# A change to a kernel

A Trainium2 kernel in Tile for eight cores. Each change is traced through the code before it is run; then its result is given, and at the end why.

## The inputs

From the reference program:

~~~python
D_MODEL = 1024
BATCH = 1
SEQ = 512
DEPTH = 2
N_A_LAYERS = DEPTH // 2
N_B_LAYERS = DEPTH - N_A_LAYERS
NORM_EPS = 1e-6
RWKV_HEAD = 64
RWKV_HEADS = D_MODEL // RWKV_HEAD
DECAY_LORA = max(32, int(round(1.8 * (D_MODEL ** 0.5) / 32)) * 32)
AAA_LORA = max(32, int(round(1.8 * (D_MODEL ** 0.5) / 32)) * 32)
GATE_LORA = max(32, int(round(0.6 * (D_MODEL ** 0.8) / 32)) * 32)
GN_EPS = RWKV_HEAD * 1e-5
N_SHIFT_MIX = 6
DIL_PATTERNS = ((128, 1), (512, 4), (2048, 16))
N_DIL_GROUPS = len(DIL_PATTERNS)
DIL_HEADS = 8
DIL_HEAD_DIM = 64
Q_WIDTH = N_DIL_GROUPS * DIL_HEADS * DIL_HEAD_DIM
ATTN_OUT_WIDTH = DIL_HEADS * DIL_HEAD_DIM
N_EXPERT_GROUPS = 4
EXPERTS_PER_GROUP = 4
N_EXPERTS = N_EXPERT_GROUPS * EXPERTS_PER_GROUP
TOP_K_INNER = 2
EXPERT_HIDDEN = D_MODEL // 2
kernel_name = "yoco_rwkv7_dilated_hmoe"
~~~

The reference program's inputs, by name, type and shape, before any split over the cores:

~~~text
x: bfloat16 [1, 512, 1024]
norm_mix_g: bfloat16 [2, 1024]
norm_ffn_g: bfloat16 [2, 1024]
rwkv_mu: bfloat16 [1, 6, 1024]
rwkv_w_r: bfloat16 [1, 1024, 1024]
rwkv_w_k: bfloat16 [1, 1024, 1024]
rwkv_w_v: bfloat16 [1, 1024, 1024]
rwkv_w0: bfloat16 [1, 1024]
rwkv_w1: bfloat16 [1, 1024, 64]
rwkv_w2: bfloat16 [1, 64, 1024]
rwkv_a0: bfloat16 [1, 1024]
rwkv_a1: bfloat16 [1, 1024, 64]
rwkv_a2: bfloat16 [1, 64, 1024]
rwkv_g1: bfloat16 [1, 1024, 160]
rwkv_g2: bfloat16 [1, 160, 1024]
rwkv_k_k: bfloat16 [1, 1024]
rwkv_k_a: bfloat16 [1, 1024]
rwkv_r_k: bfloat16 [1, 16, 64]
rwkv_ln_w: bfloat16 [1, 1024]
rwkv_ln_b: bfloat16 [1, 1024]
rwkv_w_o: bfloat16 [1, 1024, 1024]
kv_norm_g: bfloat16 [1024]
w_kv: bfloat16 [1024, 3072]
attn_w_q: bfloat16 [1, 1024, 1536]
attn_w_o: bfloat16 [1, 512, 1024]
moe_w_grp: bfloat16 [2, 1024, 4]
moe_b_grp: bfloat16 [2, 4]
moe_w_exp: bfloat16 [2, 1024, 16]
moe_b_exp: bfloat16 [2, 16]
moe_w_gate: bfloat16 [2, 16, 1024, 512]
moe_w_up: bfloat16 [2, 16, 1024, 512]
moe_w_down: bfloat16 [2, 16, 512, 1024]
final_norm_g: bfloat16 [1024]
~~~

## The kernel

This version passes the check below. Parts that the changes do not touch are left out, as marked.

~~~python
import numpy as np
import ml_dtypes
import concourse.bass as bass
import concourse.tile as tile
from concourse import mybir
BF = mybir.dt.bfloat16
HF = mybir.dt.float16
FR = mybir.dt.float32r
F32 = mybir.dt.float32
ALU = mybir.AluOpType
AF = mybir.ActivationFunctionType
AX = mybir.AxisListType
ds = bass.ds
GROUPS = [list(range(8))]
ALL = ("core_a", "core_b", "hbm")
CEN = 38.8
EPS = 1e-6
GN_EPS = 64 * 1e-5
def input_shard_spec():
    return {
        "rwkv_w_r": (None, None, ALL),
        "rwkv_w_k": (None, None, ALL),
# ... lines 23 to 37 left out
def _const_table():
# ... lines 39 to 43 left out
    NEG = -1e30
# ... lines 45 to 60 left out
CAP = 192
def _sel_table():
    s = np.zeros((8, 40), np.float32)
    s[1:, 36] = 1.0
    for c in range(8):
        s[c, c // 2] = 1.0
        s[c, 4 + 2 * c] = 1.0
        s[c, 20 + 2 * c + 1] = 1.0
    return s.reshape(1, 320).astype(ml_dtypes.bfloat16)
def _route_table():
    p = np.arange(64)[:, None]
    f = np.arange(128)[None, :] % 64
    t = np.zeros((128, 256 + CAP), np.float32)
    t[0:64, 0:128] = p < f
    t[0:64, 128:256] = p == f
    t[:, 256:] = np.arange(CAP)[None, :]
    return t.astype(ml_dtypes.bfloat16)
def kernel(tc: tile.TileContext, ins: dict, outs: list) -> None:
# ... lines 79 to 84 left out
    class Pinned:
        def __init__(self, eng):
            self.eng = eng
            self.last = None
        def follow(self, ins):
            cur = (nc.cur_bb, ins.ins.name)
            if self.last is not None and self.last[0] is nc.cur_bb:
                tc.add_manual_dep(ins.ins, self.last[1], mybir.DependencyInfo(
                    mybir.DependencyClass.NoSync, mybir.DependencyReason.DATA), reason="issue order")
            self.last = cur
            return ins
        def __getattr__(self, nm):
            fn = getattr(self.eng, nm)
            def call(*a, **k):
                return self.follow(fn(*a, **k))
            return call
    V, S, G, T = nc.vector, nc.scalar, nc.gpsimd, nc.tensor
    VP, SP_, GP, TP = Pinned(V), Pinned(S), Pinned(G), Pinned(T)
    def bc(ap, shape, axis):
        return ap.unsqueeze(axis).to_broadcast(shape)
    with (
        tc.tile_pool(name="cst", bufs=1) as cst,
        tc.tile_pool(name="wts", bufs=1) as wts,
        tc.tile_pool(name="xch", bufs=1) as xch,
        tc.tile_pool(name="ps", bufs=8, space=bass.MemoryType.PSUM) as pp,
    ):
        def psum(shape, dt=F32, name="ps"):
            return pp.tile(shape, dt, name=name, tag="ps")
        ct = cst.tile([128, 18, 128], BF, name="ct")
        idb = ct[:, 0, :]
        bones = ct[:, 1, :]
        idh = cst.tile([128, 128], HF, name="idh")
        vrow = cst.tile([128, 128], BF, name="vrow")
        vT = cst.tile([128, 128], F32, name="vT")
        ones = cst.tile([128, 128], BF, name="ones")
        sel = cst.tile([64, 40], BF, name="sel")
        rt = cst.tile([128, 256 + CAP], BF, name="rt")
        rbias = cst.tile([64, 2, 20], BF, name="rbias")
        rw = cst.tile([128, 2, 8, 20], BF, name="rw")
        rwf = cst.tile([128, 2, 8, 20], F32, name="rwf")
        cb = cst.tile([128, 3], F32, name="cb")
        dm = cst.tile([128, 2], F32, name="dm")
# ... lines 127 to 129 left out
        NLE = "natural_log_exp_and_others"
        S.preload_act_table_set(NLE)
        def rsq(dst, srca, scale, bias):
            S.activation(dst, srca, AF.Ln, scale=scale, bias=bias)
            S.activation(dst, dst, AF.Exp, scale=-0.5)
        hT = cst.tile([128, 8, 64], F32, name="hT")
        def warmup(n):
            w_ps = psum([128, 512])
            for _ in range(n):
                TP.matmul(w_ps[:], lhsT=idb, rhs=ct[:, 2:6, :], start=True, stop=True)
        wo = wts.tile([128, 8, 1024], BF, name="wo")
        wq = wts.tile([128, 8, 192], BF, name="wq")
        wk = wts.tile([128, 8, 192], BF, name="wk")
        wv = wts.tile([128, 8, 192], BF, name="wv")
        awo = wts.tile([64, 8, 1024], BF, name="awo")
        def moe_tiles(pool, l):
            return (
                pool.tile([128, 2, 8, 512], BF, name=f"wg{l}"),
                pool.tile([128, 2, 8, 512], BF, name=f"wu{l}"),
                pool.tile([128, 2, 4, 1024], BF, name=f"wd{l}"),
            )
        def moe_load(l, tl):
            wg, wu, wd = tl
            for e in range(2):
                nc.sync.dma_start(out=wg[:, e], in_=ins["moe_w_gate"][l, e].rearrange("(p k) f -> p k f", k=8))
                nc.sync.dma_start(out=wu[:, e], in_=ins["moe_w_up"][l, e].rearrange("(p k) f -> p k f", k=8))
            for e in range(2):
                nc.sync.dma_start(out=wd[:, e], in_=ins["moe_w_down"][l, e].rearrange("(p f) n -> p f n", f=4))
# ... lines 158 to 160 left out
        with ExitStack() as es:
            ro = es.enter_context(tc.tile_pool(name="ro", bufs=1))
            epj = ExitStack()
            rk = epj.enter_context(tc.tile_pool(name="rk", bufs=1))
            xt = [rk.tile([128, 1024], BF, name=f"x{i}", tag=f"x{i}") for i in range(4)]
            x2 = ins["x"][0]
            vl = nc.gpsimd
            xo = rk.tile([65, 1024], BF, name="xo")
# ... lines 169 to 187 left out
            for nm, n in (("k", 128), ("wa", 128), ("r", 128), ("v", 128), ("g1", 160)):
                Wt[nm] = rk.tile([128, 8, n], BF, name="Wb" + nm)
                if nm in "krv":
                    Wmt[nm] = rk.tile([128, 8, n], HF, name="Wm" + nm)
# ... lines 192 to 198 left out
            w2a2 = rk.tile([128, 128], BF, name="w2a2")
            nc.sync.dma_start(out=w2a2[0:64, :], in_=ins["rwkv_w2"][0])
            nc.sync.dma_start(out=w2a2[64:128, :], in_=ins["rwkv_a2"][0])
            g2a = rk.tile([128, 128], BF, name="g2a")
            g2b = rk.tile([32, 128], BF, name="g2b")
            nc.sync.dma_start(out=g2a[:], in_=ins["rwkv_g2"][0, 0:128, :])
            nc.sync.dma_start(out=g2b[:], in_=ins["rwkv_g2"][0, 128:160, :])
            lnw = ro.tile([128, 128], BF, name="lnw")
            lnb = ro.tile([128, 128], BF, name="lnb")
# ... lines 208 to 215 left out
            sE = rk.tile([128, 3, 64], HF, name="sE")
            E0R = rk.tile([128, 8, 3, 64], HF, name="E0R")
# ... lines 218 to 235 left out
            st = rk.tile([128, 16], F32, name="st")
            xnT = rk.tile([128, 8, 520], HF, name="xnT")
            xx = rk.tile([128, 8, 512], HF, name="xx")
            V.memset(xnT[:, :, 0:1], 0.0)
            warm = rk.tile([128, 512], BF, name="warm", tag="sq")
# ... lines 241 to 246 left out
            def wmix(eng, keys):
                for key, o, n, mi in parts:
                    if key in keys:
                        eng.tensor_tensor(Wmt[key][:, :, o:o + n], Wt[key][:, :, o:o + n],
                                          bc(vrow[:, MU + mi * 8:MU + mi * 8 + 8], [128, 8, n], 2), ALU.mult)
            def mkxx(i):
                VP.tensor_tensor(xx[:, :, i * 128:(i + 1) * 128], xnT[:, :, i * 128:(i + 1) * 128],
                                 xnT[:, :, 1 + i * 128:1 + (i + 1) * 128], ALU.subtract)
            dgs = {}
            def mkdg(i):
                dgs[i] = rk.tile([128, 128], HF, name="dg", tag="dg", bufs=4)
                VP.tensor_scalar(dgs[i][:], idh[:], st[:, 8 + i:9 + i], None, ALU.mult)
            GP.tensor_copy(vT[:, 96:101], vrow[:, 96:101])
            sc = rk.tile([128, 8], F32, name="sc")
# ... lines 261 to 268 left out
            dgo = rk.tile([65, 65], HF, name="dgo")
            xno = rk.tile([128, 8, 65], HF, name="xno")
            xxo = rk.tile([128, 8, 64], HF, name="xxo", tag="xxo")
            xmo = rk.tile([128, 3, 8, 64], HF, name="xmo", tag="E1")
            mus = vrow[:, MU:MU + 48].rearrange("p (a k) -> p a k", k=8)
            def square(src_, n, c):
                junk = rk.tile([128, 1024], BF, name="junk", tag="junk", bufs=1)
                SP_.activation(junk[0:n], src_, AF.Square, accum_out=st[0:n, c:c + 1])
                SP_.activation(st[0:n, 8 + c:9 + c], st[0:n, c:c + 1], AF.Ln, scale=1.0 / 1024, bias=cb[0:n, 0:1])
                SP_.activation(st[0:n, 8 + c:9 + c], st[0:n, 8 + c:9 + c], AF.Exp, scale=-0.5)
            def own():
                VP.tensor_tensor(st[0:1, 12:13], st[0:1, 12:13], sel[0:1, 36:37], ALU.mult)
                VP.tensor_scalar(dgo[:], idh[0:65, 0:65], st[0:65, 12:13], None, ALU.mult)
                for a in range(2):
                    tp = psum([128, 4, 65])
                    for k in range(4):
                        TP.matmul(tp[:, k, :], lhsT=xo[:].rearrange("t (p k) -> t k p", k=8)[:, 4 * a + k, :], rhs=dgo[:], start=True, stop=True)
                    ops_ = tp
                    own_ps.append(ops_)
            own_ps = []
            def own1():
                for a in range(2):
                    VP.tensor_tensor(xno[:, 4 * a:4 * a + 4, :], own_ps[a][:], bc(vT[:, NMIX + 4 * a:NMIX + 4 * a + 4], [128, 4, 65], 2), ALU.mult)
                VP.tensor_tensor(xxo[:], xno[:, :, 0:64], xno[:, :, 1:65], ALU.subtract)
            def ownmix(q, eng, mi, st_):
                if st_ == 0:
                    eng.tensor_tensor(xmo[:, q], xxo[:], bc(mus[:, mi, :], [128, 8, 64], 2), ALU.mult)
                else:
                    eng.tensor_tensor(xmo[:, q], xmo[:, q], xno[:, :, 1:65], ALU.add)
            def own2():
                op_ = psum([128, 3, 64])
                for q, o0, n, key, c0, o_ in ((0, 0, 64, "wa", 0, 0), (1, 64, 64, "wa", 64, 0), (2, 0, 128, "g1", 0, 1), (2, 0, 32, "g1", 128, 2)):
                    for k in range(8):
                        TP.matmul(op_[o0:o0 + n, o_, :], lhsT=Wt[key][:, k, c0:c0 + n], rhs=xmo[:, q, k, :], start=(k == 0), stop=(k == 7))
                SP_.activation(sE[0:64, 0, :], op_[0:64, 0, :], AF.Tanh)
                SP_.copy(sE[64:128, 0, :], op_[64:128, 0, :])
                SP_.activation(sE[:, 1, :], op_[:, 1, :], AF.Tanh, scale=0.5)
                SP_.activation(sE[0:32, 2, :], op_[0:32, 2, :], AF.Tanh, scale=0.5)
                SP_.activation(sE[:, 1:3, :], sE[:, 1:3, :], AF.Identity, scale=0.5, bias=cb[:, 2:3])
            tps_ = {}
            def tile_(i):
                tps_[i] = []
                for a in range(2):
                    tp = psum([128, 4, 128])
                    for k in range(4):
                        TP.matmul(tp[:, k, :], lhsT=xt[i][:].rearrange("t (p k) -> t k p", k=8)[:, 4 * a + k, :], rhs=dgs[i][:], start=True, stop=True)
                    tps_[i].append(tp)
            def evx(i):
                for a in range(2):
                    tp = tps_[i][a]
                    cs = slice(1 + i * 128, 1 + (i + 1) * 128)
                    if a and i >= 2:
                        for k in range(4):
                            SP_.mul(xnT[:, 4 + k, cs], tp[:, k, :], vT[:, NMIX + 4 + k:NMIX + 5 + k])
                    else:
                        VP.tensor_tensor(xnT[:, 4 * a:4 * a + 4, cs], tp[:],
                                         bc(vT[:, NMIX + 4 * a:NMIX + 4 * a + 4], [128, 4, 128], 2), ALU.mult)
            def hot(n):
                for _ in range(n):
                    TP.matmul(wps_[:], lhsT=ones[:], rhs=warm[:], start=True, stop=True)
# ... lines 329 to 362 left out
            with tc.collective(replica_groups=GROUPS, shared_outs=[E0R[:]], sems=1) as cc:
                i0 = cc.remote_dma_broadcast_einops(E0R[:].rearrange("p r a t -> p r (a t)"), sE[:].rearrange("p a t -> p (a t)"), remote_sem=cc.sems[0], repeat="R p f -> S p R f")
                cc.wait_inc(cc.sems[0], i0, acquire=[E0R[:]])
            for i in range(1, 4):
                mkxx(i)
            G.tensor_copy(vT[:, 16:32], vrow[:, 16:32])
            G.tensor_copy(vT[:, 80:96], vrow[:, 80:96])
            rkb = rk.tile([128, 2], BF, name="rkb")
# ... lines 371 to 373 left out
            def projx(ps, key, ks=range(8)):
                for k in ks:
                    TP.matmul(ps, lhsT=Wt[key][:, k, :], rhs=xnT[:, k, 1:513], start=(k == 0), stop=False)
            def projm(ps, key, ks=range(8)):
                for k in ks:
                    TP.matmul(ps, lhsT=Wmt[key][:, k, :], rhs=xx[:, k, :], start=False, stop=(k == 7))
            def rt_(name, shape=None, dt=F32):
                return rk.tile(shape or [128, 512], dt, name=name)
# ... lines 382 to 386 left out
            thz = rk.tile([128, 512], F32, name="thz", tag="thz")
            tha = rt_("tha")
            sq = rk.tile([128, 512], BF, name="sq", tag="sq")
# ... lines 390 to 401 left out
            CL = 0.5 * float(np.exp(-0.5))
            lw = rk.tile([128, 512], F32, name="lw", tag="lw")
            VP.tensor_scalar(lw[:], thz[:], -CL, -CL, ALU.mult, ALU.add)
            smask = rk.tile([128, 512], F32, name="smask", tag="smask")
            V.memset(smask[:], 1.0)
            V.memset(smask[:].rearrange("p (c t) -> p c t", c=4)[:, :, 0:1], 0.0)
            rn = rk.tile([128, 512], F32, name="rn", tag="x2")
            VP.tensor_scalar(rn[:], ssp[:], 1e-24, None, ALU.max)
            L = rk.tile([128, 512], F32, name="L", tag="thz")
            VP.tensor_tensor_scan(L[:], smask[:], lw[:], 0.0, ALU.mult, ALU.add)
            E1 = rk.tile([128, 4, 130], F32, name="E1", tag="E1")
# ... lines 413 to 415 left out
            PC = ro.tile([128, 4], F32, name="PC")
            PCc = rk.tile([128, 4], F32, name="PCc")
# ... lines 418 to 423 left out
            kkn = rk.tile([128, 512], F32, name="kkn", tag="x0")
            t1 = rk.tile([128, 512], F32, name="t1", tag="x3")
            kp = rk.tile([128, 512], F32, name="kp", tag="x1")
            av = rk.tile([128, 512], F32, name="av", tag="junk")
            bv = rk.tile([128, 512], F32, name="bv", tag="x2")
# ... lines 429 to 432 left out
            sga = rk.tile([128, 8, 64], HF, name="sga", tag="xxo")
            sgb = rk.tile([32, 8, 64], HF, name="sgb")
            GP.tensor_copy(sga[:], E0R[:, :, 1, :])
            GP.tensor_copy(sgb[:], E0R[0:32, :, 2, :])
            KR = ro.tile([128, 4, 2, 128], FR, name="KR")
            KZ = ro.tile([128, 4, 2, 128], HF, name="KZ")
            bh = ro.tile([128, 4, 128], FR, name="bh")
            kh = ro.tile([128, 4, 128], FR, name="kh")
            c4 = lambda t: t[:].rearrange("p (c t) -> p c t", c=4)
            ECEN = float(np.exp(-CEN))
# ... lines 443 to 452 left out
            bhp = ro.tile([128, 4, 128], HF, name="bhp")
            khp = ro.tile([128, 4, 128], HF, name="khp")
            dpc = ro.tile([128, 4, 64], F32, name="dpc")
# ... lines 456 to 464 left out
            def vproj_(j):
                for k in range(8):
                    TP.matmul(vps2[:, j, :], lhsT=xnT[:, k, 1 + j * 128:129 + j * 128], rhs=Wt["v"][:, k, :],
                             start=(k == 0), stop=False)
                    TP.matmul(vps2[:, j, :], lhsT=xx[:, k, j * 128:128 + j * 128], rhs=Wmt["v"][:, k, :],
                             start=False, stop=(k == 7))
            vproj_(0)
            vproj_(1)
            RAD = ro.tile([128, 4, 2, 3, 128], HF, name="RAD")
            DT = RAD[:, :, :, 0, :]
            RA = RAD[:, :, :, 1:3, :]
            DN = ro.tile([128, 4, 2, 128], HF, name="DN")
            QM = ro.tile([128, 4, 2, 3, 128], HF, name="QM")
            G.tensor_copy(RA[:, :, :, 1, :], ct[:, 0:1, :].unsqueeze(1).to_broadcast([128, 4, 2, 128]))
            for j in range(4):
                for h in range(2):
# ... lines 481 to 490 left out
                    else:
                        QU = ro.tile([128, 3, 128], F32, name="QU", tag="QU", bufs=2)
# ... lines 493 to 497 left out
            vb = ro.tile([128, 4, 128], HF, name="vb")
# ... lines 499 to 503 left out
            gg = ro.tile([128, 4, 128], F32, name="gg")
# ... lines 505 to 508 left out
            bon = ro.tile([128, 4, 2], F32, name="bon")
            V.tensor_copy(bon[:], bops[:])
            Kt = ro.tile([128, 4, 128], HF, name="Kt")
            Bt = ro.tile([128, 4, 128], HF, name="Bt")
            Z = ro.tile([128, 4, 2, 128], HF, name="Z")
# ... lines 514 to 524 left out
            rk = es.enter_context(tc.tile_pool(name="ch", bufs=1, reuse_waits="tile"))
            cpi = [0]
            def evac(dst, srcp):
                cpi[0] ^= 1
                if cpi[0]:
                    V.tensor_copy(dst, srcp)
                else:
                    S.copy(dst, srcp)
            probs = lambda hf: [(hf, h) for h in range(2)]
            def mm4(lt, rt2, name, hf):
                ps = psum([128, 2, 128])
                for q, (j, h) in enumerate(probs(hf)):
                    T.matmul(ps[:, q, :], lhsT=lt[:, j, h, :], rhs=rt2[:, j, h, :], start=True, stop=True)
                return ps
            def new(name):
                return rk.tile([128, 4, 2, 128], HF, name=name)
            d2n, d2t, d4n, d4t, d8n = [new(n) for n in ("d2n", "d2t", "d4n", "d4t", "d8n")]
            def sqr(dst, lt, rt2):
                for hf in range(4):
                    ps = mm4(lt, rt2, "x", hf)
                    evac(dst[:, hf], ps[:])
            def addev(ps, dst, mms, r):
                cpi[0] ^= 1
                dve = cpi[0]
                for h, (o, l_, r_) in enumerate(mms):
                    if not dve:
                        T.matmul(o, lhsT=idb, rhs=r_, start=True, stop=False)
                    T.matmul(o, lhsT=l_, rhs=r_, start=bool(dve), stop=True)
                if dve:
                    V.tensor_tensor(dst, ps, r, ALU.add)
                else:
                    S.copy(dst, ps)
            def apply(dst, ln, srct, nu):
                for j in range(4):
                    ps = psum([128, 2, nu, 128])
                    addev(ps[:], dst[:, j], [(ps[:, h], ln[:, j, h, :], srct[:, j, h]) for h in range(2)], srct[:, j])
            RB = rk.tile([128, 4, 2, 2, 128], HF, name="RB")
# ... lines 562 to 586 left out
            def apply1(dst, lt, srct):
                for j in range(4):
                    ps = psum([128, 2, 128])
                    addev(ps[:], dst[:, j], [(ps[:, h, :], lt[:, j, h, :], srct[:, j, h, :]) for h in range(2)], srct[:, j])
# ... lines 591 to 597 left out
            WU = DN
            for hf in range(4):
# ... lines 600 to 602 left out
                evac(WU[:, hf], ps[:])
            rmp = psum([128, 4, 128])
            gp = psum([128, 4, 64])
            dp = psum([128, 4, 64])
            for j in range(4):
                for h in range(2):
# ... lines 609 to 611 left out
                    T.matmul(dp[hs, j, :], lhsT=Bt[:, j, hs], rhs=WU[:, j, h, 64:128], start=False, stop=True)
                    T.matmul(rmp[hs, j, :], lhsT=WU[:, j, h, 0:64], rhs=QM[:, j, h, 0, :], start=True, stop=True)
            Gc = rk.tile([128, 4, 64], HF, name="Gc")
            Rm = rk.tile([128, 4, 128], HF, name="Rm")
            VP.tensor_tensor(Gc[:], gp[:], dpc[:], ALU.add)
            Dp = rk.tile([128, 2, 64], F32, name="Dp")
            Sx = rk.tile([128, 4, 2, 64], HF, name="Sx")
            G.memset(Sx[:], 0.0)
            for h in range(2):
                hs = slice(64 * h, 64 * h + 64)
                S.copy(Sx[hs, 1, h, :], dp[hs, 0, :])
            S.copy(Dp[:], dp[:, 1:3, :])
            for j in range(1, 3):
                for h in range(2):
                    hs = slice(64 * h, 64 * h + 64)
                    sp = psum([128, 64])
                    T.matmul(sp[hs, :], lhsT=Gc[hs, j, :], rhs=Sx[hs, j, h, :], start=True, stop=True)
                    VP.tensor_tensor(Sx[hs, j + 1, h, :], sp[hs, :], Dp[hs, j - 1, :], ALU.add)
            VP.tensor_tensor(Rm[:], rmp[:], KZ[:, :, 1, :], ALU.add)
            lg_ = rk.tile([128, 4, 128], F32, name="lg_")
            G.tensor_tensor(lg_[:], gg[:], bc(lnw[:], [128, 4, 128], 1), ALU.mult)
            bl = rk.tile([128, 4, 128], F32, name="bl")
# ... lines 634 to 636 left out
            yq = rk.tile([128, 2, 4, 64], F32, name="yq")
            s1 = rk.tile([128, 2, 4], F32, name="s1")
            s2 = rk.tile([128, 2, 4], F32, name="s2")
            m2 = rk.tile([128, 2, 4], F32, name="m2")
            nb = rk.tile([128, 2, 4], F32, name="nb")
            yps = []
            for h in range(2):
                hs = slice(64 * h, 64 * h + 64)
                yp = psum([128, 4, 64])
                for j in range(4):
                    T.matmul(yp[:, j, :], lhsT=QM[:, j, h, 2, :], rhs=vb[:, j, hs], start=True, stop=False)
                    T.matmul(yp[:, j, :], lhsT=QM[:, j, h, 0, :], rhs=WU[:, j, h, 64:128], start=False, stop=(j == 0))
                    if j:
                        T.matmul(yp[:, j, :], lhsT=Rm[:, j, :], rhs=Sx[:, j, h, :], start=False, stop=True)
                S.activation(yq[:, h], yp[:], AF.Square)
                V.tensor_reduce(s1[:, h], yp[:], AX.X, ALU.add)
                V.tensor_reduce(s2[:, h], yq[:, h], AX.X, ALU.add)
                yps.append(yp)
            warmup(9)
            V.tensor_tensor(nb[:], s1[:], s1[:], ALU.mult)
            V.scalar_tensor_tensor(m2[:], s2[:], 64.0, nb[:], ALU.mult, ALU.subtract)
            V.tensor_scalar(m2[:], m2[:], 0.0, None, ALU.max)
            rsq(m2[:], m2[:], 1.0 / 4096, cb[:, 1:2])
            V.scalar_tensor_tensor(nb[:], s1[:], -1.0 / 64, m2[:], ALU.mult, ALU.mult)
            yn = rk.tile([128, 4, 2, 64], F32, name="yn")
# ... lines 662 to 664 left out
            ygb = rk.tile([128, 4, 128], HF, name="ygb")
# ... lines 666 to 671 left out
            for j in range(4):
                T.transpose(ytp[:, j, :], ygb[:, j, :], idh[:])
            s_1 = xch.tile([128, 8, 64], HF, name="s_1")
            S.copy(s_1[:].rearrange("p s t -> p (s t)"), ytp[:].rearrange("p j t -> p (j t)"))
        r_1 = xch.tile([128, 8, 64], HF, name="r_1")
        def a2a(dst, srct):
            with tc.collective(replica_groups=GROUPS, shared_outs=[dst], sems=1) as cc:
                inc = cc.remote_dma_broadcast_einops(dst, srct, remote_sem=cc.sems[0], rearrange="R p S f -> S p R f")
                cc.wait_inc(cc.sems[0], inc, acquire=[dst])
        warmup(6)
        a2a(r_1[:], s_1[:])
        with tc.tile_pool(name="p2", bufs=1) as p2, tc.tile_pool(name="xc2", bufs=1) as xch:
            moe1 = moe_tiles(p2, 1)
            wqh, wkh, wvh = [w[:].bitcast(HF) for w in (wq, wk, wv)]
            hnorm = lambda nm, dt: p2.tile([128, 8, 64], dt, name=nm)
            for l in range(2):
                G.tensor_tensor(rwf[:, l], rw[:, l], bc(vT[:, NFFN + 8 * l:NFFN + 8 * l + 8], [128, 8, 20], 2), ALU.mult)
            def rstd_of(tag):
                sqh = p2.tile([128, 8, 64], BF, name="sqh" + tag, tag="sqh")
                S.activation(sqh[:], hT[:], AF.Square)
                ps = psum([128, 64])
                for m in range(8):
                    T.matmul(ps[:], lhsT=ones[:], rhs=sqh[:, m, :], start=(m == 0), stop=(m == 7))
                rs = p2.tile([128, 64], F32, name="rs" + tag, tag="rs")
                rsq(rs[:], ps[:], 1.0 / 1024, cb[:, 0:1])
                return rs
# ... lines 698 to 703 left out
            def moe(l, tl):
                wg, wu, wd = tl
                def tt(nm, shape, dt=F32, p=p2, **k):
                    return p.tile(shape, dt, name=f"{nm}{l}", tag=nm, **k)
# ... lines 708 to 712 left out
                def lpm(ms):
                    for m in ms:
                        TP.matmul(lp[:], lhsT=hT[:, m, :], rhs=rwf[:, l, m, :], start=(m == 0), stop=(m == 7))
# ... lines 716 to 730 left out
                OA = tt("OA", [64, 8, 4], BF, xch)
                GA = tt("GA", [64, 8, 16], BF, xch)
                so_ = tt("so_", [64, 4], BF, xch)
                gt = tt("gt", [64, 4, 4], BF, xch)
                with tc.collective(replica_groups=GROUPS, shared_outs=[XTa, XTb, OA[:], GA[:]], sems=4) as cc:
# ... lines 736 to 783 left out
                    V.tensor_tensor(gt[:], bc(oh[:], [64, 4, 4], 2), bc(wi[:], [64, 4, 4], 1), ALU.mult)
                    i3 = cc.remote_dma_broadcast_einops(GA[:], gt[:].rearrange("p a b -> p (a b)"), remote_sem=cc.sems[2], repeat="R p f -> S p R f")
                    cc.wait_inc(cc.sems[1], i2, acquire=[OA[:]])
                    cc.wait_inc(cc.sems[0], i1, acquire=[XTa])
                    cc.wait_inc(cc.sems[3], i4, acquire=[XTb])
                    cc.wait_inc(cc.sems[2], i3, acquire=[GA[:]])
                po = tt("po", [64, 8, 4])
                V.tensor_tensor(po[:], OA[:], bc(sel[:, 0:4], [64, 8, 4], 1), ALU.mult)
                M_ = tt("M_", [64, 8], BF)
                with nc.allow_low_precision("one nonzero term per sum"):
                    V.tensor_reduce(M_[:], po[:], AX.X, ALU.add)
                Mi = tt("Mi", [64, 8])
                V.tensor_tensor_scan(Mi[:], ones[0:64, 0:8], M_[:], 0.0, ALU.mult, ALU.add)
                Mx = tt("Mx", [64, 9], BF)
                V.tensor_tensor(Mx[:, 0:8], Mi[:], M_[:], ALU.subtract)
                V.tensor_copy(Mx[:, 8:9], Mi[:, 7:8])
                pm = psum([128, 32])
                T.matmul(pm[:, 0:8], lhsT=I2, rhs=M_[:], start=True, stop=True)
                T.matmul(pm[:, 16:17], lhsT=ones[0:64, :], rhs=Mx[:, 8:9], start=True, stop=True)
                T.matmul(pm[:, 8:16], lhsT=U2, rhs=M_[:], start=True, stop=False)
                T.matmul(pm[:, 8:16], lhsT=ones[0:64, :], rhs=Mx[:, 0:8], start=False, stop=True)
                warmup(6)
                pms = tt("pms", [128, 17])
                V.tensor_copy(pms[:], pm[:, 0:17])
                cnt = tt("cnt", [1, 1], mybir.dt.int32)
                V.tensor_copy(cnt[:], pms[0:1, 16:17])
                SX = [xch.tile([128, 8, 2, 64], HF, name=f"SX{l}_{i}", tag=f"SX{i}") for i in range(4)]
                gst = {}
                def late():
                    pg_ = tt("pg_", [64, 8, 2, 16])
                    V.tensor_tensor(pg_[:], GA[:].unsqueeze(2).to_broadcast([64, 8, 2, 16]),
                                    sel[:, 4:36].rearrange("p (e i) -> p e i", e=2).unsqueeze(1).to_broadcast([64, 8, 2, 16]), ALU.mult)
                    gst["g"] = tt("gs_", [64, 8, 2], HF)
                    with nc.allow_low_precision("one nonzero term per sum"):
                        V.tensor_reduce(gst["g"][:], pg_[:], AX.X, ALU.add)
                    if l == 0:
                        for w_ in moe1:
                            for e in range(2):
                                V.tensor_copy(w_[0:16, e, 0, 0:1], GA[0:16, 7, 15:16])
                        moe_load(1, moe1)
                        GP.tensor_tensor(wqh, wq[:], bc(vT[:, NMIX + 8:NMIX + 16], [128, 8, 192], 2), ALU.mult)
                        GP.tensor_tensor(wkh, wk[:], bc(vT[:, KVG:KVG + 8], [128, 8, 192], 2), ALU.mult)
                        GP.tensor_tensor(wvh, wv[:], bc(vT[:, KVG:KVG + 8], [128, 8, 192], 2), ALU.mult)
                def round_(r, emit):
                    ps_ = pms
                    if r:
                        ps_ = tt(f"pr{r}", [128, 16])
                        V.tensor_copy(ps_[:, 0:8], pms[:, 0:8])
                        V.tensor_scalar(ps_[:, 8:16], pms[:, 8:16], -float(CAP * r), None, ALU.add)
                    P = mo.tile([128, 8, CAP], HF, name=f"P{l}{r}", tag="P")
                    for R in range(8):
                        V.tensor_scalar(P[:, R, :], iota, ps_[:, 8 + R:9 + R], ps_[:, R:R + 1], ALU.is_equal, ALU.mult)
                    XS = mo.tile([128, 8, CAP], HF, name=f"XS{l}{r}", tag="XS")
                    for b2 in range(2):
                        bk = [psum([128, 2, CAP]) for _ in range(2)]
# ... lines 839 to 848 left out
                    hd = mo.tile([128, 2, 4, CAP], HF, name=f"hd{l}{r}", tag="hdd")
                    for e in range(2):
                        for f in range(4):
# ... lines 852 to 856 left out
                            sl = mo.tile([128, CAP], HF, name=f"sl{l}", tag="sl", bufs=2)
# ... lines 858 to 873 left out
                    PT = mo.tile([128, 2, 512], HF, name=f"PT{l}{r}", tag="XS")
                    Y = p2.tile([128, 2, 1024], HF, name=f"Y{l}{r}", tag="hd")
                    for b, (s0, n) in enumerate(blks):
                        evac(PT[0:n, b, :], pt[b][0:n, :])
                    for a in range(2):
                        ye = [psum([128, 512]) for _ in range(2)]
# ... lines 880 to 882 left out
                        y0 = mo.tile([128, 512], HF, name=f"y0{l}", tag="y0")
# ... lines 884 to 891 left out
                    y0 = mo.tile([128, 512], HF, name=f"y0{l}", tag="y0")
# ... lines 893 to 896 left out
                    for m in range(8):
                        pd = psum([128, 512])
                        for b, (s0, n) in enumerate(blks):
                            T.matmul(pd[:], lhsT=Y[0:n, b, :].rearrange("p (d m) -> p m d", m=8)[:, m, :], rhs=PT[0:n, b, :], start=(b == 0), stop=(b == 1))
                        emit(m, pd)
                def first(m, pd):
                    evac(SX[m // 2][:, :, m % 2, :], pd[:].rearrange("p (s t) -> p s t", s=8))
                def more(m, pd):
                    d = SX[m // 2][:, :, m % 2, :]
                    V.tensor_tensor(d, d, pd[:].rearrange("p (s t) -> p s t", s=8), ALU.add)
                with tc.tile_pool(name=f"mo{l}", bufs=1) as mo:
                    round_(0, first)
                    nv = nc.values_load(cnt[0:1, 0:1], min_val=0, max_val=512)
                    with tc.If(nv > CAP):
                        round_(1, more)
                        round_(2, more)
                NP = 4
                RX = [xch.tile([128, 8, 128], HF, name=f"RX{l}_{i}", tag=f"RX{i}") for i in range(NP)]
                with tc.collective(replica_groups=GROUPS, shared_outs=[r[:] for r in RX], sems=NP) as cc:
                    incs = []
                    for i in range(NP):
                        incs.append(cc.remote_dma_broadcast_einops(
                            RX[i][:], SX[i][:].rearrange("p s q t -> p s (q t)"), remote_sem=cc.sems[i],
                            rearrange="R p S f -> S p R f"))
                    warmup(4)
                    for i in range(NP):
                        cc.wait_inc(cc.sems[i], incs[i], acquire=[RX[i][:]])
                rps_ = [psum([128, 512]) for _ in range(2)]
                for i in range(NP):
                    for R in range(8):
                        T.matmul(rps_[i // 2][:, (i % 2) * 128:(i % 2) * 128 + 128], lhsT=idh[:], rhs=RX[i][:, R, :], start=(R == 0), stop=(R == 7))
                for i in range(2):
                    hv = hT[:, 4 * i:4 * i + 4, :].rearrange("p a b -> p (a b)")
                    V.tensor_tensor(hv, hv, rps_[i][:, 0:256], ALU.add)
            moe(0, moe0)
            rs = rstd_of("a")
            sa = xch.tile([128, 8, 64], HF, name="sa", tag="sx")
            HAt = xch.tile([128, 2, 8, 4, 64], HF, name="HA", tag="XA")
            with tc.collective(replica_groups=GROUPS, shared_outs=[HAt[:, 0], HAt[:, 1]], sems=2) as cc:
                ia = []
                for q in range(2):
                    ms = slice(4 * q, 4 * q + 4)
                    V.tensor_tensor(sa[:, ms, :], hT[:, ms, :], bc(rs[:], [128, 4, 64], 1), ALU.mult)
                    ia.append(cc.remote_dma_broadcast_einops(HAt[:, q], sa[:, ms, :], remote_sem=cc.sems[q], repeat="R p m f -> S p R m f"))
                warmup(12)
                for q in range(2):
                    cc.wait_inc(cc.sems[q], ia[q], acquire=[HAt[:, q]])
            def HA(r, k):
                return HAt[:, k // 4, r, k % 4, :]
            with tc.tile_pool(name="at", bufs=1) as at:
                pq, pk = psum([128, 512]), psum([128, 512])
                p2q, p2k = psum([64, 512]), psum([128, 512])
                for kk in (range(4), range(4, 8)):
                    for ps_, w in ((pq, wqh), (pk, wkh)):
                        for k in kk:
                            TP.matmul(ps_[:], lhsT=w[:, k, 0:128], rhs=HA(slice(0, 8), k), start=(k == 0), stop=(k == 7))
                    for k in kk:
                        TP.matmul(p2q[:], lhsT=wqh[:, k, 128:192], rhs=HA(slice(0, 8), k), start=(k == 0), stop=(k == 7))
                        TP.matmul(p2k[64:128, :], lhsT=wkh[:, k, 128:192], rhs=HA(slice(0, 8), k), start=(k == 0), stop=(k == 7))
                q01 = at.tile([128, 512], HF, name="q01")
                k01 = at.tile([128, 512], HF, name="k01")
                q2 = at.tile([64, 512], HF, name="q2")
                k2 = at.tile([64, 512], HF, name="k2")
                SP_.mul(q01[:], pq[:], 0.125)
                VP.tensor_copy(k01[:], pk[:])
                SP_.mul(q2[:], p2q[:], 0.125)
                VP.tensor_copy(k2[:], p2k[64:128, :])
                va = at.tile([128, 4, 192], HF, name="va")
                qs = {0: q01[0:64], 1: q01[64:128], 2: q2[:]}
                ks = {0: k01[0:64], 1: k01[64:128], 2: k2[:]}
                PP = p2.tile([128, 4, 10, 128], HF, name="PP", tag="hd")
                P1 = at.tile([128, 9, 128], HF, name="P1")
                st_ = {}
                def lists(i):
                    return {0: list(range(max(0, i - 1), i + 1)), 1: list(range(i + 1)), 2: list(range(i + 1))}
                mend = {0: 10, 1: 14, 2: 18}
                def scores(i):
                    isl = slice(i * 128, i * 128 + 128)
                    L_ = lists(i)
                    mx = at.tile([128, 4], F32, name="mx", tag="mx", bufs=4)
                    sps = {}
                    for g in range(3):
                        n = len(L_[g])
                        sps[g] = psum([128, n, 128])
                        TP.matmul(sps[g][:], lhsT=idb, rhs=ct[:, mend[g] - n:mend[g], :], start=True, stop=False)
                    for g in range(3):
                        n = len(L_[g])
                        for q, jj in enumerate(L_[g]):
                            TP.matmul(sps[g][:, q, :], lhsT=qs[g][:, isl], rhs=ks[g][:, jj * 128:(jj + 1) * 128], start=False, stop=(q == n - 1))
                        VP.tensor_reduce(mx[:, g:g + 1], sps[g][:], AX.XY, ALU.max)
                    nm_ = at.tile([128, 1], F32, name="nm_", tag="nm_", bufs=4)
                    VP.tensor_reduce(nm_[:], mx[:, 0:3], AX.X, ALU.max, negate=True)
                    la = at.tile([128, 4], F32, name="la", tag="la", bufs=4)
                    P = {3: PP[:, 1], 2: PP[:, 0], 1: P1[:, 0:6], 0: P1[:, 6:9]}[i]
                    o = 0
                    blocks = []
                    for g in range(3):
                        n = len(L_[g])
                        SP_.activation(P[:, o:o + n, :], sps[g][:], AF.Exp, bias=nm_[:], accum_out=la[:, g:g + 1])
                        blocks += [(g, jj) for jj in L_[g]]
                        o += n
                    st_[i] = (la, blocks)
                def vproj(ii):
                    pv = psum([128, 2, 192])
                    for q, i in enumerate(ii):
                        for k in range(8):
                            for r in range(2):
                                TP.matmul(pv[64 * r:64 * r + 64, q, :], lhsT=HA(2 * i + r, k), rhs=wvh[:, k, :],
                                          start=(k == 0), stop=(k == 7))
                    VP.tensor_copy(va[:, ii[0]:ii[0] + 2, :], pv[:])
                def outp(i):
                    la, blocks = st_[i]
                    P = {3: PP[:, 1], 2: PP[:, 0], 1: P1[:, 0:6], 0: P1[:, 6:9]}[i]
                    PT = PP[:, 2 + i % 2]
                    o = len(blocks)
                    ls = at.tile([128, 1], F32, name="ls", tag="ls", bufs=2)
                    op = psum([128, 64])
                    half = (o + 1) // 2
                    tps = []
                    for q0 in range(0, o, half):
                        qn = min(half, o - q0)
                        tp = psum([128, qn, 128], HF)
                        for q in range(qn):
                            TP.transpose(tp[:, q, :], P[:, q0 + q, :], idh[:])
                        (VP.tensor_copy if q0 == 0 else SP_.copy)(PT[:, q0:q0 + qn, :], tp[:])
                    VP.tensor_reduce(ls[:], la[:, 0:3], AX.X, ALU.add)
                    VP.reciprocal(ls[:], ls[:])
                    for q, (g, jj) in enumerate(blocks):
                        TP.matmul(op[:], lhsT=PT[:, q, :], rhs=va[:, jj, g * 64:(g + 1) * 64], start=(q == 0), stop=(q == o - 1))
                    ob = at.tile([128, 64], HF, name=f"ob{i}")
                    VP.tensor_scalar(ob[:], op[:], ls[:], None, ALU.mult)
                    st_[i] = ob
                scores(3)
                vproj((0, 1))
                scores(2)
                vproj((2, 3))
                scores(1)
                outp(3)
                scores(0)
                outp(2)
                outp(1)
                outp(0)
                otp = psum([64, 512], HF)
                for i in (3, 2, 1, 0):
                    TP.transpose(otp[:, i * 128:i * 128 + 128], st_[i][:], idh[:])
                s_5 = xch.tile([64, 8, 64], HF, name="s_5")
                r_5 = xch.tile([64, 8, 64], HF, name="r_5")
                S.copy(s_5[:].rearrange("p a b -> p (a b)"), otp[:])
            warmup(4)
            a2a(r_5[:], s_5[:])
            aps_ = psum([128, 8, 64])
            for m in range(8):
                for k in range(8):
                    T.matmul(aps_[:, m, :], lhsT=awo[:, k, :].rearrange("p (d m) -> p m d", m=8)[:, m, :], rhs=r_5[:, k, :], start=(k == 0), stop=(k == 7))
            V.tensor_tensor(hT[:], hT[:], aps_[:], ALU.add)
            moe(1, moe1)
            sqf = p2.tile([128, 8, 64], BF, name="sqf", tag="sqh")
            S.activation(sqf[:], hT[:], AF.Square)
            hf_ = p2.tile([128, 8, 64], HF, name="hf_", tag="hg")
            V.tensor_tensor(hf_[:], hT[:], bc(vT[:, FNG:FNG + 8], [128, 8, 64], 2), ALU.mult)
            ssf = psum([128, 1])
            for a in range(2):
                for m in range(8):
                    T.matmul(ssf[64 * a:64 * a + 64, :], lhsT=sqf[:, m, :], rhs=ones[:, 0:1], start=(m == 0), stop=(m == 7))
            tpf = psum([128, 8, 64], HF)
            for m in range(8):
                for a in range(2):
                    hs = slice(64 * a, 64 * a + 64)
                    T.transpose(tpf[hs, m, :], hf_[hs, m, :], idh[hs, hs])
            rsf = p2.tile([128, 1], F32, name="rsf", tag="rsf")
            rsq(rsf[:], ssf[:], 1.0 / 1024, cb[:, 0:1])
            so = xch.tile([128, 64, 8], BF, name="so")
            for q in range(2):
                ps_ = slice(32 * q, 32 * q + 32)
                dst = so[:, ps_, :].rearrange("t p m -> t m p")
                if q == 0:
                    S.mul(dst, tpf[:, :, ps_], rsf[:])
                else:
                    V.tensor_scalar(dst, tpf[:, :, ps_], rsf[:], None, ALU.mult)
            o4 = out[0].rearrange("(r p) (a q f) -> a q p r f", p=64, a=2, q=2)
            ROt = xch.tile([128, 2, 8, 256], BF, name="RO", tag="XA")
            ROs = [ROt[:, q] for q in range(2)]
            with tc.collective(replica_groups=GROUPS, shared_outs=ROs, sems=2) as cc:
                ii = [cc.remote_dma_broadcast_einops(ROs[q], so[:, 32 * q:32 * q + 32, :].rearrange("t p m -> t (p m)"), remote_sem=cc.sems[q], repeat="R p f -> S p R f") for q in range(2)]
                for q in range(2):
                    cc.wait_inc(cc.sems[q], ii[q], acquire=[ROs[q]])
            for q in range(2):
                nc.sync.dma_start(out=o4[0, q], in_=ROs[q][0:64])
                nc.scalar.dma_start(out=o4[1, q], in_=ROs[q][64:128])
~~~

## The check

Each version is built for the chip and then run in the instruction-level simulator with its race detector on. The run must end, and the outputs must be finite and agree with the reference within bounds. A version can fail by a data race, a semaphore race, a deadlock, NaN or inf, wrong values, a read of memory that it has not written, or a refusal by the build. The simulator fills memory that was never written with NaN and refuses most reads of bytes that still belong to an earlier tile. Tile gives a tile its slot at its first write; tiles of one tag take their slots in the order in which the code first writes them, while other ready work may be reordered; a deadlock over slots is found when the kernel is built. The race detector takes semaphore waits and drains, with what follows from them, as order. Queue order serves between TensorE's matmuls and transposes, except in the row-tile case below; on another engine it does not order a compute instruction's write after an earlier compute instruction's read, whatever the distance. It also counts as data races, when nothing orders them, two engines on one PSUM bank and 32-partition quadrant, reads included; two matmuls from different row tiles of one tiling mode into one bank and quadrant; and two Pool instructions in which different Q7 cores both read or both write the same 16 partitions, the cores being counted from each operand's start partition. A wait on an engine's compute instruction covers its earlier compute instructions. Most reads of SBUF or PSUM bytes last written under another tensor's name are refused, padding included.

## Change 1, to the kernel above

~~~diff
--- before.py
+++ after.py
@@ -614,6 +614,7 @@
             Gc = rk.tile([128, 4, 64], HF, name="Gc")
             Rm = rk.tile([128, 4, 128], HF, name="Rm")
             VP.tensor_tensor(Gc[:], gp[:], dpc[:], ALU.add)
+            VP.tensor_tensor(Rm[:], rmp[:], KZ[:, :, 1, :], ALU.add)
             Dp = rk.tile([128, 2, 64], F32, name="Dp")
             Sx = rk.tile([128, 4, 2, 64], HF, name="Sx")
             G.memset(Sx[:], 0.0)
@@ -627,7 +628,6 @@
                     sp = psum([128, 64])
                     T.matmul(sp[hs, :], lhsT=Gc[hs, j, :], rhs=Sx[hs, j, h, :], start=True, stop=True)
                     VP.tensor_tensor(Sx[hs, j + 1, h, :], sp[hs, :], Dp[hs, j - 1, :], ALU.add)
-            VP.tensor_tensor(Rm[:], rmp[:], KZ[:, :, 1, :], ALU.add)
             lg_ = rk.tile([128, 4, 128], F32, name="lg_")
             G.tensor_tensor(lg_[:], gg[:], bc(lnw[:], [128, 4, 128], 1), ALU.mult)
             bl = rk.tile([128, 4, 128], F32, name="bl")
@@ -652,7 +652,7 @@
                 V.tensor_reduce(s1[:, h], yp[:], AX.X, ALU.add)
                 V.tensor_reduce(s2[:, h], yq[:, h], AX.X, ALU.add)
                 yps.append(yp)
-            warmup(9)
+            warmup(16)
             V.tensor_tensor(nb[:], s1[:], s1[:], ALU.mult)
             V.scalar_tensor_tensor(m2[:], s2[:], 64.0, nb[:], ALU.mult, ALU.subtract)
             V.tensor_scalar(m2[:], m2[:], 0.0, None, ALU.max)
@@ -806,7 +806,12 @@
                 pms = tt("pms", [128, 17])
                 V.tensor_copy(pms[:], pm[:, 0:17])
                 cnt = tt("cnt", [1, 1], mybir.dt.int32)
-                V.tensor_copy(cnt[:], pms[0:1, 16:17])
+                pc_ = psum([1, 4])
+                for R in range(8):
+                    T.matmul(pc_[:], lhsT=ones[0:64, 0:1], rhs=OA[:, R, :], start=(R == 0), stop=(R == 7))
+                cmx = tt("cmx", [1, 1])
+                V.tensor_reduce(cmx[:], pc_[:], AX.X, ALU.max)
+                V.tensor_copy(cnt[:], cmx[:])
                 SX = [xch.tile([128, 8, 2, 64], HF, name=f"SX{l}_{i}", tag=f"SX{i}") for i in range(4)]
                 gst = {}
                 def late():
@@ -832,7 +837,7 @@
                         V.tensor_scalar(ps_[:, 8:16], pms[:, 8:16], -float(CAP * r), None, ALU.add)
                     P = mo.tile([128, 8, CAP], HF, name=f"P{l}{r}", tag="P")
                     for R in range(8):
-                        V.tensor_scalar(P[:, R, :], iota, ps_[:, 8 + R:9 + R], ps_[:, R:R + 1], ALU.is_equal, ALU.mult)
+                        (GP if R == 7 else VP).tensor_scalar(P[:, R, :], iota, ps_[:, 8 + R:9 + R], ps_[:, R:R + 1], ALU.is_equal, ALU.mult)
                     XS = mo.tile([128, 8, CAP], HF, name=f"XS{l}{r}", tag="XS")
                     for b2 in range(2):
                         bk = [psum([128, 2, CAP]) for _ in range(2)]
@@ -904,30 +909,38 @@
                 def more(m, pd):
                     d = SX[m // 2][:, :, m % 2, :]
                     V.tensor_tensor(d, d, pd[:].rearrange("p (s t) -> p s t", s=8), ALU.add)
+                NP = 4
+                RX = [xch.tile([128, 8, 128], HF, name=f"RX{l}_{i}", tag=f"RX{i}")[:] for i in range(NP)]
+                def exchange(rx):
+                    with tc.collective(replica_groups=GROUPS, shared_outs=rx, sems=NP) as cc:
+                        incs = []
+                        for i in range(NP):
+                            incs.append(cc.remote_dma_broadcast_einops(
+                                rx[i], SX[i][:].rearrange("p s q t -> p s (q t)"), remote_sem=cc.sems[i],
+                                rearrange="R p S f -> S p R f"))
+                        for i in range(NP):
+                            cc.wait_inc(cc.sems[i], incs[i], acquire=[rx[i]])
+                def reduce(rx):
+                    rps_ = [psum([128, 512]) for _ in range(2)]
+                    for i in range(NP):
+                        for R in range(8):
+                            T.matmul(rps_[i // 2][:, (i % 2) * 128:(i % 2) * 128 + 128], lhsT=idh[:], rhs=rx[i][:, R, :], start=(R == 0), stop=(R == 7))
+                    for i in range(2):
+                        hv = hT[:, 4 * i:4 * i + 4, :].rearrange("p a b -> p (a b)")
+                        V.tensor_tensor(hv, hv, rps_[i][:, 0:256], ALU.add)
                 with tc.tile_pool(name=f"mo{l}", bufs=1) as mo:
                     round_(0, first)
                     nv = nc.values_load(cnt[0:1, 0:1], min_val=0, max_val=512)
+                    exchange(RX)
                     with tc.If(nv > CAP):
-                        round_(1, more)
+                        round_(1, first)
                         round_(2, more)
-                NP = 4
-                RX = [xch.tile([128, 8, 128], HF, name=f"RX{l}_{i}", tag=f"RX{i}") for i in range(NP)]
-                with tc.collective(replica_groups=GROUPS, shared_outs=[r[:] for r in RX], sems=NP) as cc:
-                    incs = []
-                    for i in range(NP):
-                        incs.append(cc.remote_dma_broadcast_einops(
-                            RX[i][:], SX[i][:].rearrange("p s q t -> p s (q t)"), remote_sem=cc.sems[i],
-                            rearrange="R p S f -> S p R f"))
+                        R2 = XT2[:].rearrange("p a r f -> p (a r f)")
+                        r2 = [R2[:, i * 1024:(i + 1) * 1024].rearrange("p (r f) -> p r f", r=8) for i in range(NP)]
+                        exchange(r2)
+                        reduce(r2)
                     warmup(4)
-                    for i in range(NP):
-                        cc.wait_inc(cc.sems[i], incs[i], acquire=[RX[i][:]])
-                rps_ = [psum([128, 512]) for _ in range(2)]
-                for i in range(NP):
-                    for R in range(8):
-                        T.matmul(rps_[i // 2][:, (i % 2) * 128:(i % 2) * 128 + 128], lhsT=idh[:], rhs=RX[i][:, R, :], start=(R == 0), stop=(R == 7))
-                for i in range(2):
-                    hv = hT[:, 4 * i:4 * i + 4, :].rearrange("p a b -> p (a b)")
-                    V.tensor_tensor(hv, hv, rps_[i][:, 0:256], ALU.add)
+                    reduce(RX)
             moe(0, moe0)
             rs = rstd_of("a")
             sa = xch.tile([128, 8, 64], HF, name="sa", tag="sx")
@@ -1018,7 +1031,9 @@
                         tp = psum([128, qn, 128], HF)
                         for q in range(qn):
                             TP.transpose(tp[:, q, :], P[:, q0 + q, :], idh[:])
-                        (VP.tensor_copy if q0 == 0 else SP_.copy)(PT[:, q0:q0 + qn, :], tp[:])
+                        (VP.tensor_copy if q0 == 0 or i == 3 else SP_.copy)(PT[:, q0:q0 + qn, :], tp[:])
+                    if i < 3:
+                        warmup(2)
                     VP.tensor_reduce(ls[:], la[:, 0:3], AX.X, ALU.add)
                     VP.reciprocal(ls[:], ls[:])
                     for q, (g, jj) in enumerate(blocks):
@@ -1031,8 +1046,8 @@
                 scores(2)
                 vproj((2, 3))
                 scores(1)
+                scores(0)
                 outp(3)
-                scores(0)
                 outp(2)
                 outp(1)
                 outp(0)
@@ -1042,7 +1057,7 @@
                 s_5 = xch.tile([64, 8, 64], HF, name="s_5")
                 r_5 = xch.tile([64, 8, 64], HF, name="r_5")
                 S.copy(s_5[:].rearrange("p a b -> p (a b)"), otp[:])
-            warmup(4)
+            warmup(6)
             a2a(r_5[:], s_5[:])
             aps_ = psum([128, 8, 64])
             for m in range(8):
~~~

### Trace

1. The diff, hunk by hunk.
- The `Rm` add moves above the `Sx` loop; it touches `rmp`, `KZ`, `Rm`.
- `warmup(9)` becomes 16.
- `cnt` now comes from a new PSUM tile `pc_` and a new `cmx`.
- In `round_`, the R = 7 column of `P` moves to `GP`, and the rest use `VP`.
- The MoE exchange becomes `exchange` and `reduce`. `exchange(RX)` stands before `tc.If`. Inside it, round 1 uses `first`, and a second exchange lands in slices of `XT2`.
- `outp`: for i = 3 both copies go to `VP`, and `warmup(2)` is added for i < 3.
- `scores(0)` moves before `outp(3)`.
- `warmup(4)` becomes 6.

2. `Rm`: is `rmp` complete at the new place? Its writes, `T.matmul(rmp[hs, j, :], ...)`, all stand in the j/h loop above the moved line. `KZ` belongs to the earlier `ro` pool and is not rewritten in the printed lines between. The add has one PSUM input, within the PSUM limit that the Trainium skill ("PSUM") gives VectorE. The first `Rm` reader is the later `yp` matmul. `rmp` is released earlier than before, so bank pressure falls.

3. Extra warmups: each call takes one `ps` slot, and every matmul writes the whole [128,512] tile with `start=True`. 512 fp32 is one bank of 2 KiB. Nobody reads `w_ps`, so its release depends only on its own matmuls. Counts of 16 and 6 add time and no dependency on another engine.

4. `pc_`: `lhsT=ones[0:64, 0:1]` and `rhs=OA[:, R, :]` have K = 64, M = 1, N = 4, both bf16. R = 0 starts, R = 1 to 6 accumulate, R = 7 stops. `OA` was acquired by `cc.wait_inc(cc.sems[1], i2, acquire=[OA[:]])`. Each output is an fp32 sum of 512 one-hot terms, exact. `V.tensor_reduce` reads [1,4] into fp32 [1,1], and the copy makes int32. `cmx` is written before it is read.
Is the value equal on all cores? `OA` is the gathered copy of every core's `so_`, and the maximum runs over all four groups rather than the core's own. Every core therefore computes the same number, between 128 and 512, and takes the same branch. That matters for the collective inside the branch: eight cores enter it or none does.

5. `P`: `iota` and `ps_` must be in SBUF for GpSimd. `pms` is a `tt` tile from `p2`, and for r > 0 `pr{r}` is too; `iota` comes from the `rt` table, its binding being in left-out lines. Both pointer scalars are fp32. The Pool write is `P[:, 7, :]`, and Vector writes columns 0 to 6, so the bytes are disjoint. All start at partition 0, so no two Q7 cores share partitions. The matmuls reading `P` are in partly omitted lines; Tile tracks the tile's writers and makes them wait for both engines. The pinned order follows program order per block, since `follow` tests `nc.cur_bb`, so it adds no backward edge.

6. The arithmetic of the new exchange. In the old form, SX = round 0 + round 1 + round 2 was sent once. In the new form, round 0 is sent to `RX`; inside the branch `first` overwrites SX with round 1 and `more` adds round 2, which is sent to `r2`. `hT` receives both sums. A core with fewer than 193 tokens gets no match in rounds 1 and 2, since its shifted positions are negative, so it sends zeros. Three rounds cover 576 rows, above 512. The shapes of both destinations are [128,8,128], and the source `p s (q t)` is [128,8,128].

7. Does `first` in round 1 overwrite SX while the first send still reads it? The send has SX as a traced source in `exchange(RX)`, before the If, and Tile orders a write after earlier accesses of a tile. `evac` is on V or S, and the block's entry has the producer's semaphore available. The write waits for the send's completion.

8. `r2`: is XT2 large enough, and free? Its declaration is left out. The view `p a r f` flattened and cut at 4 × 1024 asks for 4096 elements. `XTa` and `XTb` are shared outputs, and the other `XA`-tagged `HAt` of 2·8·4·64 = 4096 fits the same geometry; the exact shape and dtype cannot be confirmed. All writes to `r2` go under XT2's own name.
Can a peer write `r2` while this core's round 2 still reads XT2 for `XS`? The slices are passed as `shared_outs`, and a collective's peers wait for its ready signals. This core's ready signal for those bytes follows its own XT2 reads. `acquire=[rx[i]]` orders the reduce's matmuls after arrival. Round 2 is the last XT2 reader in this layer, so nothing wants the old content.

9. Semaphores: the first exchange has four sems and four waits, i = 0 to 3. The branch makes its own `tc.collective` with four more. Each wait uses its own `incs[i]`. If the branch is skipped, it is skipped on all eight cores, so no increment arrives without its wait. How the builder numbers or clears these sems across an If is not shown.

10. `reduce`: two PSUM tiles each, columns 0 to 255 of one bank. Two groups per bank run one after the other: i = 0 ends at R = 7 before i = 1 starts. The second `start` clears the first group's bits but not its data, and that group needs no more additions. The branch's `hT` add precedes the outer one in program order, and Vector's same-tile dependency is tracked. `warmup(4)` now stands after the If, with `ct` and `idb` long written.

11. Attention order: four `scores` calls are live before `outp(3)`. `la`, `mx` and `nm_` have `bufs=4`, so four live `la` tiles exactly fit, and none of them is needed a fifth time. P areas: 3 in `PP[:,1]`, 2 in `PP[:,0]`, 1 in `P1[:,0:6]`, 0 in `P1[:,6:9]` with 3 blocks; all are disjoint. PT uses `PP[:,2]` and `PP[:,3]`.
PSUM: `scores(0)` needs three banks. Earlier score banks are freed by the exp activations, all before it in the pinned order. In `outp(2)`, two `tp` banks, one warmup bank and then `op` make four; the `tp` banks are freed by VP and SP_ copies that do not wait for the warmup. No slot cycle is left.

12. Weighing: every traced place closes. The riskiest new access is the remote write into XT2 inside the branch, closed by `shared_outs=rx` together with the uniform `cnt` from `pc_`. The remaining doubts are XT2's hidden declaration and the builder's handling of a collective within `tc.If`. The forecast is that the version passes.

Verdict before the run: it passes the check (chance of passing: 72 in 100).

### Result

The version passed the check.

## Why change 1 passed

A near version deadlocked:

~~~text
concourse.bass_interp.DeadlockException: Deadlock detected!
Tile XA0_2621 (needed by I-2622, InstRemoteDMABroadcastHostgenTriggerAnt from kernel.py::915) is waiting for a slot of tag 'XA' of pool 'xc2' (bufs=1); all of that tag's slots are held by XA0_1324.
If the tiles on a line above must be live at the same time, raise bufs= for their tag or give some of them another tag.
Core 0, ins I-2624, InstRemoteDMABroadcastHostgenTriggerAnt from kernel.py::918 deadlocked waiting for instruction I-2622, InstRemoteDMABroadcastHostgenTriggerAnt from kernel.py::915 to complete in instruction I-2624
[cut]
~~~

From that version to this one:

~~~diff
--- before.py
+++ after.py
@@ -936,6 +936,6 @@
                         round_(1, first)
                         round_(2, more)
-                        R2 = tt("XA", [128, NP, 8, 128], HF, xch)
-                        r2 = [R2[:, i] for i in range(NP)]
+                        R2 = XT2[:].rearrange("p a r f -> p (a r f)")
+                        r2 = [R2[:, i * 1024:(i + 1) * 1024].rearrange("p (r f) -> p r f", r=8) for i in range(NP)]
                         exchange(r2)
                         reduce(r2)
~~~

The change could most easily have broken where the second exchange inside `tc.If(nv > CAP)` finds its landing buffer. In the near version that buffer was a new tile, `R2 = tt("XA", [128, NP, 8, 128], HF, xch)`. Tag `XA` of pool `xc2` has `bufs=1`, and the message says its only slot is held by `XA0_1324`. The broadcast trigger I-2622 needs `XA0_2621` and never gets the slot, and I-2624 waits for I-2622. The holder is likely the layer's gathered tokens, whose release had not come when I-2622 asked for the slot; the message names the tile but not what keeps it alive.

The passing version writes `R2 = XT2[:].rearrange("p a r f -> p (a r f)")` and cuts four slices of 1024 elements. No new tile is made, so no slot is requested. The reuse becomes an ordinary dependency on the earlier accesses of XT2, and the bytes keep XT2's name.

The branch itself is sound because `cnt` is the maximum over the four groups of the gathered `OA`, so all eight cores take the same arm. Inside it, `cc.wait_inc` executes nothing; the matmuls of `reduce(r2)`, which read the acquired slices, wait for the count.

On a chip. No chip run of this version is shown, and a pass in the simulator leaves that open.

The trace in hindsight. The forecast was right. Step 8 decided it: the landing bytes are slices of XT2 under XT2's own name. It asked about size and peers' writes, and did not name the slot that a fresh `XA` tile would need.

Step 11 holds: the exps that free the banks of the three earlier `scores` calls all stand before `scores(0)` in the code, and its own three banks are freed by its own exps.

The 4096 elements, 576 rows and `bufs=4` recount correctly. Steps 5 and 8 rested partly on left-out lines (`iota`, XT2's declaration). The pass settles, for the check, that XT2 is large enough for the view and that a collective within `tc.If` builds; whether the run took that arm is not shown.

To carry over. When a collective's landing buffer is added in a conditional arm, check whether it asks for a new tile of a `bufs=1` tag whose slot an earlier tile may still hold, or views a tile already live; and check that every core takes the same arm.
